# A change to a kernel

A Trainium2 kernel in Tile for eight cores. Each change is traced through the code before it is run; then its result is given, and at the end why.

## The inputs

From the reference program:

~~~python
D_MODEL = 1024
BATCH = 1
SEQ = 512
DEPTH = 1
CHUNK = 64
EPS = 1e-6
LRU_WIDTH = D_MODEL
LRU_HEADS = 8
LRU_HEAD_DIM = LRU_WIDTH // LRU_HEADS
LRU_CONV = 4
LRU_C = 8.0
CONV_WIDTH = D_MODEL
CONV_GROUPS = 8
CONV_K = 3
N_BRANCHES = 2
IN_COLS = 2 * LRU_WIDTH + 3 * CONV_WIDTH + N_BRANCHES * D_MODEL
PEER_HEADS = 8
PEER_NKEYS = 128
PEER_N = PEER_NKEYS * PEER_NKEYS
PEER_DKEY = 256
PEER_HALF = PEER_DKEY // 2
PEER_TOPK = 16
PEER_BLOCK = 128
kernel_name = "hybrid_rglru_shortconv_peer"
_drawn_inputs = setup_float32
def setup_float32(seed: int = 0) -> dict:
    key = jax.random.key(0)
    ks = jax.random.split(key, 20)
    f = jnp.float32
    L = DEPTH
    def nrm(k, shape, scale):
        return jax.random.normal(k, shape, f) * scale
    x = nrm(ks[0], (BATCH, SEQ, D_MODEL), 1.0)
    norm1_g = 1.0 + nrm(ks[1], (L, D_MODEL), 0.02)
    w_in = nrm(ks[2], (L, D_MODEL, IN_COLS), D_MODEL ** -0.5)
    conv_a_w = nrm(ks[3], (L, LRU_CONV, LRU_WIDTH), LRU_CONV ** -0.5)
    conv_a_b = nrm(ks[4], (L, LRU_WIDTH), 0.01)
    w_a = nrm(ks[5], (L, LRU_HEADS, LRU_HEAD_DIM, LRU_HEAD_DIM), LRU_HEAD_DIM ** -0.5)
    b_a = nrm(ks[6], (L, LRU_WIDTH), 0.01)
    w_x = nrm(ks[7], (L, LRU_HEADS, LRU_HEAD_DIM, LRU_HEAD_DIM), LRU_HEAD_DIM ** -0.5)
    b_x = nrm(ks[8], (L, LRU_WIDTH), 0.01)
    a_init = jax.random.uniform(ks[9], (L, LRU_WIDTH), f, 0.9, 0.999)
    sig = a_init ** (1.0 / LRU_C)
    lru_lambda = jnp.log(sig) - jnp.log1p(-sig)
    conv_b_w = nrm(ks[10], (L, CONV_K, CONV_WIDTH), CONV_K ** -0.5)
    w_out = nrm(ks[11], (L, D_MODEL, D_MODEL), D_MODEL ** -0.5)
    norm2_g = 1.0 + nrm(ks[12], (L, D_MODEL), 0.02)
    peer_wq = nrm(ks[13], (L, D_MODEL, PEER_HEADS * PEER_DKEY), D_MODEL ** -0.5)
    peer_subkeys = nrm(ks[14], (L, PEER_HEADS, 2, PEER_NKEYS, PEER_HALF), PEER_HALF ** -0.5)
    peer_u = nrm(ks[15], (L, PEER_N, D_MODEL), D_MODEL ** -0.5)
    peer_v = nrm(ks[16], (L, PEER_N, D_MODEL), PEER_HEADS ** -0.5)
    final_g = 1.0 + nrm(ks[17], (D_MODEL,), 0.02)
    return {"x": x, "norm1_g": norm1_g, "w_in": w_in, "conv_a_w": conv_a_w, "conv_a_b": conv_a_b,
            "w_a": w_a, "b_a": b_a, "w_x": w_x, "b_x": b_x, "lru_lambda": lru_lambda,
            "conv_b_w": conv_b_w, "w_out": w_out, "norm2_g": norm2_g, "peer_wq": peer_wq,
            "peer_subkeys": peer_subkeys, "peer_u": peer_u, "peer_v": peer_v, "final_g": final_g}
def setup_float32(seed=0):
    import zlib
    import numpy as np
    out = dict(_drawn_inputs(seed))
    spreads = {}
    factors = {'b_a': 51.297, 'b_x': 38.198, 'final_g': 8.238}
    for name, (base, spread) in spreads.items():
        noise = np.random.default_rng([zlib.crc32(name.encode()), seed]).standard_normal(out[name].shape)
        drawn = base * np.exp(spread * noise) if base else spread * noise
        out[name] = __import__('jax').numpy.asarray(drawn.astype(out[name].dtype))
    for name, factor in factors.items():
        out[name] = (out[name] * factor).astype(out[name].dtype)
    return out
def setup_inputs():
    return {k: jnp.asarray(v).astype(jnp.bfloat16) for k, v in setup_float32(0).items()}
~~~

## The kernel

This version passes the check below.

~~~python
from concourse import mybir
import concourse.bass as bass
from concourse.masks import make_identity
BF = mybir.dt.bfloat16
F32 = mybir.dt.float32
U32 = mybir.dt.uint32
A = mybir.AluOpType
AF = mybir.ActivationFunctionType
AX = mybir.AxisListType
GROUPS = [list(range(8))]
EPS = 1e-6
def input_shard_spec():
    a = ("core_a", "core_b", "hbm")
    return {
        "conv_a_w": (None, None, a),
        "conv_a_b": (None, a),
        "w_a": (None, a, None, None),
        "b_a": (None, a),
        "w_x": (None, a, None, None),
        "b_x": (None, a),
        "lru_lambda": (None, a),
        "conv_b_w": (None, None, a),
        "peer_wq": (None, None, a),
        "peer_subkeys": (None, a, None, None, None),
        "peer_u": (None, a, None),
        "peer_v": (None, a, None),
    }
def kernel(tc, ins, outs):
    nc = tc.nc
    pid = nc.sync.partition_id()
    out = outs[0][0]
    E = mybir.EngineType
    with tc.sbuf_pool(name="sb", bufs=1) as sb, tc.psum_pool(name="ps", bufs=1) as ps:
        mgr = [sb.tile([128, 8, 32], BF, name=f"mgr{h}") for h in range(2)]
        xall = [sb.tile([128, 8, 8, 32], BF, name=f"xall{h}") for h in range(2)]
        pk = [sb.tile([128, 96], BF, name=f"pk{h}") for h in range(2)]
        gt = [sb.tile([128, 8, 256], BF, name=f"gt{m}") for m in range(4)]
        orx = [sb.tile([64, 8, 256], BF, name=f"orx{m}") for m in range(3)]
        orl = [sb.tile([128, n], BF, name=f"orl{d}") for d, n in enumerate((512, 384, 128))]
        fin = [sb.tile([128, 1024], BF, name=f"fin{m}") for m in range(3)]
        fil = [sb.tile([128, 512], BF, name=f"fil{d}") for d in range(2)]
        shared = [t[:] for t in mgr + xall + pk + gt + orx + orl + fin + fil]
        with tc.collective(replica_groups=GROUPS, shared_outs=shared, sems=21) as cc:
            sems = list(cc.sems)
            def send(dst, src, **how):
                sem = sems.pop(0)
                inc = cc.remote_dma_broadcast_einops(dst, src, remote_sem=sem, **how)
                cc.wait_inc(sem, inc, acquire=[dst])
            K = dict(tc=tc, nc=nc, ins=ins, out=out, sb=sb, ps=ps, pid=pid, send=send, mgr=mgr,
                     xall=xall, pk=pk, gt=gt, orx=orx, orl=orl, fin=fin, fil=fil)
            with tc.manual_schedule(engines={E.PE, E.DVE, E.Activation, E.SP, E.Pool}):
                with tc.sbuf_pool(name="arena", bufs=1) as arena:
                    body(arena=arena, **K)
def rstd(nc, r, ms, nhalf, eps=EPS):
    nc.gpsimd.tensor_scalar(out=r, in0=ms, scalar1=eps, scalar2=None, op0=A.add)
    nc.gpsimd.tensor_tensor(out=r, in0=r, in1=nhalf[0 : r.shape[0], 0:1], op=A.pow)
class At:
    def __init__(self, arena, offset):
        self.arena, self.offset = arena, offset
    def tile(self, shape, dtype, name, bufs=1):
        n = {BF: 2, F32: 4, U32: 4}[dtype]
        for s in shape[1:]:
            n *= s
        n = (n + 31) // 32 * 32
        if not hasattr(self, "seen"):
            self.seen = {}
        if name not in self.seen:
            self.seen[name] = self.offset
            self.offset += n * bufs
        return self.arena.tile(shape, dtype, name=name, bufs=bufs, offset=self.seen[name])
def body(*, tc, nc, ins, out, sb, arena, ps, pid, send, mgr, xall, pk, gt, orx, orl, fin, fil):
    V, S, T, P = nc.vector, nc.scalar, nc.tensor, nc.gpsimd
    ld = nc.sync.dma_start
    a_x, a_w, a_v, ea = At(arena, 0), At(arena, 16384), At(arena, 30720), At(arena, 63488)
    def mm_tile(name="mm", bufs=4):
        return ps.tile([128, 512], F32, name=name, bufs=bufs)
    def tp_tile():
        return ps.tile([128, 8, 128], BF, name="tp", bufs=2)
    lam = ea.tile([1, 128], BF, name="lam")
    nc.scalar.dma_start(out=lam[:], in_=ins["lru_lambda"][:, :])
    a_g = At(arena, 47104)
    g1 = a_g.tile([128, 1024], BF, name="g1")
    nc.scalar.dma_start(out=g1[:], in_=ins["norm1_g"][0:1, :].broadcast_to([128, 1024]))
    rows = ea.tile([10, 128], BF, name="rows")
    nhalf = sb.tile([128, 1], F32, name="nhalf")
    P.memset(nhalf[:], -0.5)
    P.dma_start(out=rows[0:4], in_=ins["conv_a_w"][0])
    P.dma_start(out=rows[7:10], in_=ins["conv_b_w"][0])
    x = a_x.tile([128, 4, 1024], BF, name="x")
    xsrc = ins["x"][0].rearrange("(m p) d -> m p d", p=128)
    win = a_w.tile([128, 8, 7, 128], BF, name="win")
    wsrc = ins["w_in"][0].rearrange("(k p) (s c) -> s p k c", p=128, s=7)
    def ld_x(m):
        ld(out=x[:, m], in_=xsrc[m])
    def ld_w(s):
        ld(out=win[:, :, s], in_=wsrc[s][:, :, bass.ds(pid * 128, 128)])
    ld_x(0)
    ld_x(1)
    ld_w(0)
    ld_w(1)
    ld(out=rows[4:5], in_=ins["conv_a_b"][:, :])
    ld(out=rows[5:6], in_=ins["b_a"][:, :])
    ld(out=rows[6:7], in_=ins["b_x"][:, :])
    ld_x(2)
    wa = ea.tile([128, 2, 128], BF, name="wa")
    ld(out=wa[:, 0], in_=ins["w_a"][0, 0])
    ld(out=wa[:, 1], in_=ins["w_x"][0, 0])
    ld_x(3)
    for s in (4, 2, 3, 5, 6):
        ld_w(s)
    xo = ea.tile([64, 1024], BF, name="xo")
    for m in range(4):
        ld(out=xo[m * 16 : m * 16 + 16], in_=ins["x"][0][bass.ds(pid * 16 + m * 128, 16), :])
    g2T = sb.tile([128, 4, 2], BF, name="g2T")
    g2src = ins["norm2_g"][0].rearrange("(b k j r) -> b j k r", b=4, k=4, r=2)
    for b in range(4):
        nc.gpsimd.dma_start(out=g2T[b * 32 : b * 32 + 32], in_=g2src[b])
    wop = a_v.tile([128, 8, 4, 128, 2], BF, name="wop")
    wo_src = ins["w_out"][0].rearrange("(k p) d -> p k d", p=128)
    a_wo = At(arena, 0), At(arena, 55296)
    wout = []
    for q in range(4):
        wout.append(a_wo[q // 2].tile([128, 2, 1024], BF, name=f"wout{q // 2}", bufs=2))
        ld(out=wout[q][:], in_=wo_src[:, 2 * q : 2 * q + 2])
    usrc = ins["peer_u"][0].rearrange("(n i) (b c) -> b i n c", i=32, b=4)
    ur = {}
    def ld_u(e):
        ur[e] = a_v.tile([128, 8, 256], BF, name="ur", bufs=4)
        for b in range(4):
            ld(out=ur[e][b * 32 : b * 32 + 32], in_=usrc[b][:, 8 * e : 8 * e + 8])
    wq = sb.tile([128, 8, 256], BF, name="wq")
    sk = ea.tile([128, 2, 128], BF, name="sk")
    seen = sb.tile([1, 8], BF, name="seen")
    def hold(ap):
        ld(out=seen[:], in_=ap)
    ident = sb.tile([128, 128], BF, name="ident")
    make_identity(nc, ident[:])
    onesb = sb.tile([128, 128], BF, name="onesb")
    V.memset(onesb[:], 1.0)
    onesf = sb.tile([32, 128], F32, name="onesf")
    V.memset(onesf[:], 1.0)
    xap = ea.tile([128, 515], BF, name="xap")
    V.memset(xap[:, 0:3], 0.0)
    cvp = ea.tile([128, 514], BF, name="cvp")
    V.memset(cvp[:, 0:2], 0.0)
    wt = mm_tile("va", 2)
    def warm_up(n):
        for _ in range(n):
            T.matmul(wt[:, 0:128], lhsT=onesb[:], rhs=onesb[:], start=True, stop=True)
    warm_up(18)
    lt = mm_tile()
    T.matmul(lt[:, 0:1], lhsT=lam[:], rhs=onesb[0:1, 0:1], start=True, stop=True)
    sp = ea.tile([128, 1], F32, name="sp")
    S.activation(sp[:], lt[:, 0:1], AF.Softplus, scale=-1.0)
    c4 = ea.tile([128, 1], F32, name="c4")
    V.tensor_scalar(out=c4[:], in0=sp[:], scalar1=-4.0, scalar2=None, op0=A.mult)
    warm_up(28)
    warm = ea.tile([128, 1], F32, name="warm")
    ss = ea.tile([128, 4], F32, name="ss")
    mse = ea.tile([128, 4], F32, name="mse")
    xT = a_x.tile([128, 8, 512], BF, name="xT")
    junk = a_g.tile([128, 1024], BF, name="junk")
    xn, r1 = {}, {}
    def squares(m):
        S.activation(junk[:], x[:, m], AF.Square, scale=1.0 / 32, accum_out=ss[:, m : m + 1])
        r1[m] = mse[:, m : m + 1]
        rstd(nc, r1[m], ss[:, m : m + 1], nhalf)
    def gain(m):
        xn[m] = ea.tile([128, 1024], BF, name="xn", bufs=2)
        V.tensor_tensor(out=xn[m][:], in0=x[:, m], in1=g1[:], op=A.mult)
    def scale(m):
        for d in (0, 512):
            V.tensor_scalar(out=xn[m][:, d : d + 512], in0=xn[m][:, d : d + 512],
                            scalar1=r1[m], scalar2=None, op0=A.mult)
    flipped = {}
    def flip(m, eng):
        tp = flipped[m] = tp_tile()
        for k in range(8):
            T.transpose(tp[:, k], xn[m][:, k * 128 : k * 128 + 128], ident[:])
        if eng is not None:
            flip_out(m, eng)
    def flip_half(m, d, eng):
        dst = xT[:, d : d + 4, m * 128 : m * 128 + 128]
        (V.tensor_copy if eng is V else S.copy)(dst, flipped[m][:, d : d + 4])
    def flip_out(m, eng):
        flip_half(m, 0, eng)
        flip_half(m, 4, eng)
    def proj(s, h, acc):
        for k in range(8):
            T.matmul(acc, lhsT=win[:, k, s], rhs=xT[:, k, h * 256 : h * 256 + 256], start=k == 0,
                     stop=k == 7)
    def f32t(name):
        return ea.tile([128, 256], F32, name=name, bufs=1)
    def bft(name):
        return ea.tile([128, 256], BF, name=name, bufs=1)
    vec = sb.tile([128, 10], F32, name="vec")
    hb = ea.tile([128, 2], F32, name="hb")
    dg = ea.tile([128, 7, 128], BF, name="dg")
    def diag(*cols):
        for q, col in cols:
            V.tensor_scalar(out=dg[:, q], in0=ident[:], scalar1=vec[:, col : col + 1],
                            scalar2=None, op0=A.mult)
    def vectors():
        vt = tp_tile()
        T.transpose(vt[:, 0, 0:10], rows[:], ident[0:10, 0:10])
        V.tensor_copy(vec[:], vt[:, 0, 0:10])
        diag((0, 0), (1, 1), (2, 2), (3, 3))
        P.tensor_scalar(out=hb[:], in0=vec[:, 5:7], scalar1=0.5, scalar2=None, op0=A.mult)
    hh = ea.tile([128, 512], F32, name="hh")
    W = [dict() for _ in range(2)]
    def lru_conv(h):
        w, c = W[h], h * 256
        acc = mm_tile()
        for q in range(4):
            T.matmul(acc[:, 0:256], lhsT=dg[:, q], rhs=xap[:, c + q : c + q + 256], start=q == 0,
                     stop=q == 3)
        w["xc"] = bft(f"xc{h}")
        S.activation(w["xc"][:], acc[:, 0:256], AF.Identity, bias=vec[:, 4:5])
    def lru_gates(h):
        lru_gates_mm(h)
        lru_gates_dve(h)
    def lru_gates_mm(h):
        w = W[h]
        acc = mm_tile()
        for q in range(2):
            T.matmul(acc[:, q * 256 : q * 256 + 256], lhsT=wa[:, q], rhs=w["xc"][:], start=True,
                     stop=True)
        w["tr"], w["ti"] = f32t(f"tr{h}"), f32t(f"ti{h}")
        S.activation(w["tr"][:], acc[:, 0:256], AF.Tanh, scale=0.5, bias=hb[:, 0:1])
        w["tl"], w["al"] = f32t(f"tl{h}"), f32t(f"al{h}")
        S.activation(w["tl"][:], w["tr"][:], AF.Tanh, scale=c4[:], bias=c4[:])
        S.activation(w["al"][:], w["tr"][:], AF.Exp, scale=c4[:], bias=c4[:])
        S.activation(w["ti"][:], acc[:, 256:512], AF.Tanh, scale=0.5, bias=hb[:, 1:2])
    def lru_gates_dve(h):
        w = W[h]
        w["a2"] = f32t(f"a2{h}")
        V.tensor_tensor(out=w["a2"][:], in0=w["al"][:], in1=w["al"][:], op=A.mult)
        V.scalar_tensor_tensor(out=w["a2"][:], in0=w["a2"][:], scalar=1.0, in1=w["tl"][:],
                               op0=A.add, op1=A.mult)
        w["ix"] = f32t(f"ix{h}")
        V.scalar_tensor_tensor(out=w["ix"][:], in0=w["ti"][:], scalar=1.0, in1=w["xc"][:],
                               op0=A.add, op1=A.mult)
    def lru_root(h):
        w = W[h]
        w["sq"] = f32t(f"sq{h}")
        S.activation(w["sq"][:], w["a2"][:], AF.Sqrt, scale=-1.0)
    def lru_scan(h):
        w, c = W[h], h * 256
        V.scalar_tensor_tensor(out=w["ix"][:], in0=w["sq"][:], scalar=0.25, in1=w["ix"][:],
                               op0=A.mult, op1=A.mult)
        V.tensor_tensor_scan(hh[:, c : c + 256], w["al"][:], w["ix"][:],
                             0.0 if h == 0 else hh[:, c - 1 : c], A.mult, A.add)
    pga = ps.tile([128, 512], F32, name="va", bufs=2)
    def gate_in(h):
        w, c = W[h], h * 256
        proj(1, h, pga[:, c : c + 256])
    def gate_poly(h):
        w, c = W[h], h * 256
        w["g3"], w["th"], w["ga"] = f32t(f"g3{h}"), f32t(f"th{h}"), f32t(f"ga{h}")
        V.tensor_copy(w["ga"][:], pga[:, c : c + 256])
        V.tensor_tensor(out=w["g3"][:], in0=w["ga"][:], in1=w["ga"][:], op=A.mult)
        V.tensor_scalar(out=w["g3"][:], in0=w["g3"][:], scalar1=0.044715, scalar2=1.0, op0=A.mult,
                        op1=A.add)
        V.tensor_tensor(out=w["g3"][:], in0=w["g3"][:], in1=w["ga"][:], op=A.mult)
    def gate_tanh(h):
        w = W[h]
        S.activation(w["th"][:], w["g3"][:], AF.Tanh, scale=0.7978845608028654)
    def gate_out(h):
        w = W[h]
        V.scalar_tensor_tensor(out=w["g3"][:], in0=w["th"][:], scalar=1.0, in1=w["ga"][:],
                               op0=A.add, op1=A.mult)
    def xa_in(h):
        acc = mm_tile()
        proj(0, h, acc[:, 0:256])
        S.copy(xap[:, 3 + h * 256 : 259 + h * 256], acc[:, 0:256])
    def cv_in(h):
        cv_in_c(h)
        cv_in_v(h)
    def cv_in_c(h):
        w, c = W[h], h * 256
        acc = mm_tile()
        proj(4, h, acc[:, 0:256])
        w["cb"] = bft(f"cb{h}")
        S.copy(w["cb"][:], acc[:, 0:256])
    def cv_in_v(h):
        w, c = W[h], h * 256
        acc = mm_tile()
        proj(2, h, acc[:, 0:256])
        V.tensor_tensor(out=cvp[:, 2 + c : 258 + c], in0=acc[:, 0:256], in1=w["cb"][:], op=A.mult)
    def cv_conv(h):
        w, c = W[h], h * 256
        w["py"] = mm_tile("va", 2) if h == 0 else mm_tile()
        for q in range(3):
            T.matmul(w["py"][:, 0:256], lhsT=dg[:, 4 + q], rhs=cvp[:, c + q : c + q + 256],
                     start=q == 0, stop=q == 2)
    def cv_out(h):
        w = W[h]
        acc = mm_tile()
        proj(3, h, acc[:, 0:256])
        w["bb"] = bft(f"bb{h}")
        S.copy(w["bb"][:], acc[:, 0:256])
        w["yb"] = f32t(f"yb{h}")
    def cv_mul(h):
        w = W[h]
        V.tensor_tensor(out=w["yb"][:], in0=w["py"][:, 0:256], in1=w["bb"][:], op=A.mult)
    def sig(h, s):
        w = W[h]
        acc = mm_tile()
        proj(s, h, acc[:, 0:256])
        w[s] = f32t(f"sg{s}{h}")
        S.activation(w[s][:], acc[:, 0:256], AF.Tanh, scale=0.5)
    def merge_a(h):
        w = W[h]
        V.scalar_tensor_tensor(out=w["g3"][:], in0=w[5][:], scalar=1.0, in1=w["g3"][:], op0=A.add,
                               op1=A.mult)
    def merge_h(h):
        w, c = W[h], h * 256
        V.tensor_tensor(out=w["g3"][:], in0=w["g3"][:], in1=hh[:, c : c + 256], op=A.mult)
    def merge(h):
        w, c = W[h], h * 256
        V.scalar_tensor_tensor(out=w["yb"][:], in0=w[6][:], scalar=1.0, in1=w["yb"][:], op0=A.add,
                               op1=A.mult)
        mg = ea.tile([128, 8, 32], BF, name="mg", bufs=2)
        V.tensor_tensor(out=mg[:].rearrange("p s (m i) -> p m s i", m=2),
                        in0=w["g3"][:].rearrange("p (m s i) -> p m s i", m=2, s=8),
                        in1=w["yb"][:].rearrange("p (m s i) -> p m s i", m=2, s=8), op=A.add)
        send(mgr[h][:], mg[:], rearrange="R p S f -> S p R f")
        hold(mg[0:1, 0, 0:8])
    uT = sb.tile([128, 4, 16, 128, 2], BF, name="uT")
    def uflip(e):
        src = ur[e // 2][:, e % 2 * 4 : e % 2 * 4 + 4].rearrange("p n c -> p (n c)").bitcast(U32)
        V.transpose(
            out=uT[:, :, e].rearrange("p k n r -> p k (n r)").bitcast(U32).rearrange(
                "p k (n i) -> p k n i", i=32),
            in_=src.rearrange("p (n k j) -> p k n j", n=4, k=4))
    skT = sb.tile([128, 2, 128], BF, name="skT")
    def kflip():
        tp = tp_tile()
        for hf in range(2):
            T.transpose(tp[:, hf], sk[:, hf], ident[:])
        V.tensor_copy(skT[:], tp[:, 0:2])
    xoT = ea.tile([128, 8, 64], BF, name="xoT")
    def oflip():
        tp = tp_tile()
        for k in range(8):
            for b in range(4):
                c = b * 256 + k // 2 * 64 + k % 2
                T.transpose(tp[b * 32 : b * 32 + 32, k, 0:64], xo[:, c : c + 63 : 2],
                            ident[0:64, 0:64])
        S.copy(xoT[:], tp[:, :, 0:64])
    hh2 = [sb.tile([128, 8, 32], BF, name=f"hh2{h}") for h in range(2)]
    g2b = g2T[:].rearrange("p k r -> p (k r)").unsqueeze(2).broadcast_to([128, 8, 32])
    def wo_mm(h):
        w = W[h]
        acc = mm_tile()
        w["wo"] = acc[:, 0:256].rearrange("p (k t) -> p k t", t=32)
        for r in range(8):
            for k in range(8):
                T.matmul(w["wo"][:, k], lhsT=wop[:, r, k // 2, :, k % 2], rhs=mgr[h][:, r],
                         start=(r, k) == (0, 0), stop=r == 7, skip_group_check=True)
    def wo_order(eng, r):
        eng.tensor_copy(wop[:, r].rearrange("p k (b j) r -> p k b (j r)", b=4),
                        wout[r // 2][:, r % 2].rearrange("p (b k c) -> p k b c", b=4, k=4))
    a_ns = At(arena, 0), At(arena, 8192)
    def norm2(h):
        w = W[h]
        hT = a_ns[h].tile([128, 8, 32], F32, name=f"hT{h}")
        V.scalar_tensor_tensor(out=hT[:], in0=w["wo"], scalar=0.5,
                               in1=xoT[:, :, h * 32 : h * 32 + 32], op0=A.mult, op1=A.add)
        hsq = a_ns[h].tile([128, 8, 32], BF, name=f"hsq{h}")
        V.tensor_tensor(out=hsq[:], in0=hT[:], in1=hT[:], op=A.mult)
        hg = a_ns[h].tile([128, 8, 32], F32, name=f"hg{h}")
        V.tensor_tensor(out=hg[:], in0=hT[:], in1=g2b, op=A.mult)
        w["hT"], w["hsq"], w["hg"] = hT, hsq, hg
    def norm2_sum(h, inside):
        w = W[h]
        hT, hsq = w["hT"], w["hsq"]
        sm = mm_tile()
        for k in range(8):
            T.matmul(sm[0:32, 0:1], lhsT=hsq[:, k], rhs=onesb[:, 0:1], start=k == 0, stop=k == 7)
        ms2 = a_ns[h].tile([32, 2], F32, name=f"ms2{h}")
        V.tensor_scalar(out=ms2[:, 0:1], in0=sm[0:32, 0:1], scalar1=1.0 / 1024, scalar2=None,
                        op0=A.mult)
        r2 = ms2[:, 1:2]
        rstd(nc, r2, ms2[:, 0:1], nhalf)
        inside()
        dr = a_ns[h].tile([32, 32], F32, name=f"dr{h}")
        V.tensor_scalar(out=dr[:], in0=ident[0:32, 0:32], scalar1=r2, scalar2=None,
                        op0=A.mult)
        w["dr"] = dr
    def norm2_out(h):
        w = W[h]
        hT, hg, dr = w["hT"], w["hg"], w["dr"]
        bc = mm_tile()
        T.matmul(bc[:, 0:32], lhsT=onesf[:], rhs=dr[:], start=True, stop=True)
        xs = a_ns[h].tile([128, 8, 32], BF, name=f"xs{h}")
        V.tensor_tensor(out=xs[:], in0=hg[:],
                        in1=bc[:, 0:32].unsqueeze(1).broadcast_to([128, 8, 32]), op=A.mult)
        send(xall[h][:].rearrange("p r k f -> p r (k f)"), xs[:].rearrange("p k f -> p (k f)"),
             repeat="R p f -> S p R f")
        hold(xs[0:1, 0, 0:8])
        P.tensor_copy(hh2[h][:], hT[:])
    qT = [sb.tile([128, 2, 2, 128], BF, name=f"qT{h}") for h in range(2)]
    def query(h):
        acc = mm_tile()
        for hf in range(2):
            o = acc[:, hf * 256 : hf * 256 + 256]
            for k in range(8):
                T.matmul(o, lhsT=wq[:, k, hf * 128 : hf * 128 + 128], rhs=xall[h][:, :, k, :],
                         start=k == 0, stop=k == 7)
        for hf in range(2):
            o = acc[:, hf * 256 : hf * 256 + 256]
            S.copy(qT[h][:, hf].rearrange("p m (r i) -> p m r i", i=16),
                   o.rearrange("p (r m i) -> p m r i", r=8, m=2))
    def scores(h):
        sc = mm_tile()[:].rearrange("p (m f n) -> p m f n", m=2, f=2)
        for m in range(2):
            for hf in range(2):
                T.matmul(sc[:, m, hf], lhsT=qT[h][:, hf, m], rhs=skT[:, hf], start=True, stop=True)
        return sc
    a_k = At(arena, 16384)
    def best16(rows):
        for s, t, x, rest in rows:
            V.max(t[:, 0:8], s)
        for s, t, x, rest in rows:
            V.match_replace(rest[:], t[:, 0:8], s, -3.0e38)
        for s, t, x, rest in rows:
            V.max_index(x[:, 0:8], t[:, 0:8], s)
        for s, t, x, rest in rows:
            V.max(t[:, 8:16], rest[:])
        for s, t, x, rest in rows:
            V.max_index(x[:, 8:16], t[:, 8:16], rest[:])
    def topk(h, sc):
        top = sb.tile([128, 2, 2, 16], F32, name="top", bufs=2)
        idx = sb.tile([128, 2, 2, 16], U32, name="idx", bufs=2)
        rows = [(sc[:, m, f], top[:, m, f], idx[:, m, f],
                 a_k.tile([128, 128], F32, name=f"rest{m}{f}")) for m in range(2)
                for f in range(2)]
        best16(rows)
        return top, idx
    SLOTS = (0, 0, 1, 16), (16, 1, 3, 8), (40, 4, 4, 4), (56, 8, 8, 1)
    first = sb.tile([128, 16, 16], BF, name="first")
    dd = sb.tile([128, 2, 2, 16], BF, name="dd")
    idp = sb.tile([128, 2, 17], BF, name="idp")
    def slot_tables():
        last = 0
        for lo, a0, na, nb in SLOTS:
            P.iota(first[:, a0 : a0 + na], [[nb, na], [0, 16]], base=lo, channel_multiplier=0,
                   allow_small_or_imprecise_dtypes=True)
            P.memset(dd[:, :, 1, a0 : a0 + 1], float(lo - last))
            if na > 1:
                P.memset(dd[:, :, 1, a0 + 1 : a0 + na], float(nb))
            last = lo + (na - 1) * nb
        P.memset(idp[:, :, 0:1], 0.0)
    def topk_pairs(top, idx):
        cand = sb.tile([128, 2, 64], F32, name="cand", bufs=1)
        for lo, a0, na, nb in SLOTS:
            sh = [128, 2, na, nb]
            V.tensor_tensor(
                out=cand[:, :, lo : lo + na * nb].rearrange("p m (a b) -> p m a b", b=nb),
                in0=top[:, :, 0, a0 : a0 + na].unsqueeze(3).broadcast_to(sh),
                in1=top[:, :, 1, 0:nb].unsqueeze(2).broadcast_to(sh), op=A.add)
        best = sb.tile([128, 2, 16], F32, name="best", bufs=1)
        pos = sb.tile([128, 2, 16], U32, name="pos", bufs=1)
        best16([(cand[:, m], best[:, m], pos[:, m],
                 a_k.tile([128, 128], F32, name=f"rest{m}0")[:, 0:64]) for m in range(2)])
        sh = [128, 2, 16]
        dl = sb.tile(sh, F32, name="dl", bufs=1)
        V.tensor_tensor(out=dl[:], in0=best[:], in1=best[:, :, 0:1].broadcast_to(sh),
                        op=A.subtract)
        th = sb.tile(sh, F32, name="th", bufs=1)
        return dict(dl=dl, th=th, pos=pos, idx=idx)
    def topk_exp(w):
        S.activation(w["th"][:], w["dl"][:], AF.Tanh, scale=0.5)
    def topk_codes(w):
        sh, pos, idx, th = [128, 2, 16], w["pos"], w["idx"], w["th"]
        ijg = sb.tile([128, 2, 3, 16], BF, name="ijg", bufs=2)
        V.tensor_copy(idp[:, :, 1:17], idx[:, :, 0])
        ib = sb.tile(sh, BF, name="ib", bufs=1)
        V.tensor_copy(ib[:], idx[:, :, 1])
        posb = sb.tile(sh, BF, name="posb", bufs=1)
        V.tensor_copy(posb[:], pos[:])
        V.tensor_tensor(out=dd[:, :, 0], in0=idp[:, :, 1:17], in1=idp[:, :, 0:16], op=A.subtract)
        ge = a_k.tile([128, 2, 16, 16], BF, name="ge")
        prd = a_k.tile([128, 2, 2, 16, 16], BF, name="prd")
        V.tensor_tensor(out=ge[:], in0=posb[:].unsqueeze(2).broadcast_to([128, 2, 16, 16]),
                        in1=first[:].unsqueeze(1).broadcast_to([128, 2, 16, 16]), op=A.is_ge)
        for m in range(2):
            V.tensor_tensor(out=prd[:, m], in0=ge[:, m].unsqueeze(1).broadcast_to([128, 2, 16, 16]),
                            in1=dd[:, m].unsqueeze(3).broadcast_to([128, 2, 16, 16]), op=A.mult)
        ab = sb.tile([128, 2, 2, 16], F32, name="ab", bufs=1)
        V.tensor_reduce(out=ab[:].rearrange("p m c k -> p (m c) k"),
                        in_=prd[:].rearrange("p m c a k -> p (m c) k a"), axis=AX.X, op=A.add)
        V.tensor_tensor(out=posb[:], in0=posb[:], in1=ab[:, :, 1], op=A.subtract)
        V.tensor_copy(ijg[:, :, 0], ab[:, :, 0])
        V.tensor_tensor(out=ge[:], in0=posb[:].unsqueeze(2).broadcast_to([128, 2, 16, 16]),
                        in1=iot[:, 0:16].unsqueeze(1).broadcast_to([128, 2, 16, 16]),
                        op=A.is_equal)
        V.tensor_tensor(out=ge[:], in0=ge[:], in1=ib[:].unsqueeze(3).broadcast_to([128, 2, 16, 16]),
                        op=A.mult)
        with nc.allow_low_precision(reason="one index below 128"):
            V.tensor_reduce(out=ijg[:, :, 1], in_=ge[:].rearrange("p m b k -> p m k b"), axis=AX.X,
                            op=A.add)
        den = sb.tile(sh, F32, name="den", bufs=1)
        V.tensor_scalar(out=den[:], in0=th[:], scalar1=-1.0, scalar2=1.0, op0=A.mult, op1=A.add)
        rden = sb.tile(sh, F32, name="rden", bufs=1)
        V.reciprocal(rden[:], den[:])
        ex = sb.tile(sh, F32, name="ex", bufs=1)
        V.scalar_tensor_tensor(out=ex[:], in0=th[:], scalar=1.0, in1=rden[:], op0=A.add,
                               op1=A.mult)
        zz = sb.tile([128, 2], F32, name="zz", bufs=1)
        V.tensor_reduce(out=zz[:], in_=ex[:], axis=AX.X, op=A.add)
        rz = sb.tile([128, 2], F32, name="rz", bufs=1)
        V.reciprocal(rz[:], zz[:])
        V.tensor_tensor(out=ijg[:, :, 2], in0=ex[:], in1=rz[:].unsqueeze(2).broadcast_to(sh),
                        op=A.mult)
        return ijg
    def picks(h, ijg):
        tq = tp_tile()
        for m in range(2):
            T.transpose(tq[0:48, m], ijg[:, m].rearrange("p c k -> p (c k)"), ident[:])
        psd = sb.tile([48, 8, 2, 16], BF, name="psd", bufs=2)
        S.copy(psd[:].rearrange("p s m i -> p m s i"),
               tq[0:48, 0:2].rearrange("p m (s i) -> p m s i", i=16))
        if h == 0:
            hold(psd[0:1, 0, 0, 0:8])
        send(pk[h][:], psd[:].rearrange("p s m i -> p s (m i)"),
             rearrange="R (c k) S f -> S (R k) (c f)", sizes={"c": 3})
    la = At(arena, 63488)
    onehot = {}
    def gates(m):
        ijg = pk[m // 2][:].rearrange("p (c m i) -> p c m i", m=2, c=3)[:, :, m % 2]
        bc = lambda c: ijg[:, c].unsqueeze(1).broadcast_to([128, 128, 16])
        oa = la.tile([128, 128, 16], BF, name="oa", bufs=2)
        ob = la.tile([128, 128, 16], BF, name="ob", bufs=2)
        V.tensor_tensor(out=ob[:], in0=iot[:], in1=bc(1), op=A.is_equal)
        V.tensor_tensor(out=oa[:], in0=iot[:], in1=bc(0), op=A.is_equal)
        (P if m % 2 else V).tensor_tensor(out=oa[:], in0=oa[:], in1=bc(2), op=A.mult)
        onehot[m] = oa, ob
    gss = {}
    def gmat(m, qs=range(4)):
        oa, ob = onehot[m]
        if m not in gss:
            gss[m] = la.tile([128, 8, 16, 16], BF, name="gs", bufs=2)
        gs = gss[m]
        for q in qs:
            gp = mm_tile()[:].rearrange("p (t i) -> p t i", t=4)
            for t in range(4):
                T.matmul(gp[:, t], lhsT=ob[:, :, 4 * q + t], rhs=oa[:, :, 4 * q + t],
                         start=True, stop=True)
            S.copy(gs[:, :, :, 4 * q : 4 * q + 4].rearrange("p s i t -> p t (s i)"), gp)
        if qs[-1] == 3:
            send(gt[m][:], gs[:].rearrange("p s i t -> p s (i t)"),
                 rearrange="R p S f -> S p R f")
    act = [At(arena, 8192 * h).tile([128, 16, 256], BF, name=f"act{h}") for h in range(2)]
    def ublock(h, e):
        acc = mm_tile()
        for q in range(2):
            for k in range(8):
                T.matmul(acc[:, q * 256 : q * 256 + 256], lhsT=uT[:, k // 2, e + q, :, k % 2],
                         rhs=xall[h][:, :, k, :], start=k == 0, stop=k == 7)
        S.activation(act[h][:, e : e + 2].rearrange("p e t -> p (e t)"), acc[:],
                     AF.Gelu_apprx_tanh)
    hps = {}
    def gated(m):
        hp = la.tile([128, 16, 128], BF, name="hp", bufs=3)
        V.tensor_tensor(
            out=hp[:].rearrange("p e (r i) -> p e r i", i=16),
            in0=act[m // 2][:].rearrange("p e (r m i) -> p e r m i", r=8, m=2)[:, :, :, m % 2],
            in1=gt[m][:].rearrange("p r (e i) -> p e r i", i=16), op=A.mult)
        hps[m] = hp
    def vblock(m, inside):
        hp = hps[m]
        os = la.tile([128, 1024], BF, name="os", bufs=2)
        acc = [mm_tile("va", 2) if m % 2 == 0 else mm_tile() for _ in range(2)]
        for e in range(16):
            for d in range(2):
                T.matmul(acc[d][:], lhsT=hp[:, e], rhs=v[e // 8][:, e % 8, d * 512 : d * 512 + 512],
                         start=e == 0, stop=e == 15)
            inside(e)
        S.copy(os[:, 0:512], acc[0][:])
        V.tensor_copy(os[:, 512:1024], acc[1][:])
        send(orx[m][:], os[:], rearrange="R (S i) (c f) -> S (c i) R f", sizes={"c": 4})
    PARTS = (0, 512), (512, 384), (896, 128)
    def vblock_last(m, inside):
        hp = hps[m]
        os = la.tile([128, 1024], BF, name="os", bufs=2)
        for d, (c, n) in enumerate(PARTS):
            acc = mm_tile()
            for e in range(16):
                T.matmul(acc[:, 0:n], lhsT=hp[:, e], rhs=v[e // 8][:, e % 8, c : c + n],
                         start=e == 0, stop=e == 15)
                inside(d, e)
            S.copy(os[:, c : c + n], acc[:, 0:n])
            send(orl[d][:], os[:, c : c + n], rearrange="R (S i) f -> S (R i) f")
        hold(os[0:1, 1016:1024])
    ys = {}
    a_y = At(arena, 16384)
    def resid(m, d):
        if m not in ys:
            ys[m] = [mm_tile() for _ in range(2)]
        c = m % 2 * 16
        for k in range(8):
            o = ys[m][d][0:16].rearrange("p (b k j r) -> p k r b j", b=2, k=4, r=2)[:, k // 2, k % 2]
            T.matmul(o, lhsT=hh2[m // 2][:, k, c : c + 16],
                     rhs=ident[:, d * 64 : d * 64 + 64], start=k == 0, stop=False,
                     skip_group_check=True)
    fin_t = {}
    def fin_sum(m, d):
        if d == 0:
            fin_t[m] = (a_y.tile([16, 1024], BF, name="yo"), a_y.tile([16, 1024], F32, name="yg"),
                        la.tile([16, 5], F32, name="s3"), a_y.tile([16, 512], BF, name="yj"))
        yo, yg, s3, yj = fin_t[m]
        c, n = PARTS[d]
        y = ys[m][c // 512][0:16, c % 512 : c % 512 + n]
        T.matmul(y, lhsT=sel[:], rhs=orl[d][:], start=False, stop=True, skip_group_check=True)
        S.activation(yj[:, 0:n], y, AF.Square, scale=1.0 / 32, accum_out=s3[:, d : d + 1])
        V.tensor_tensor(out=yg[:, c : c + n], in0=y, in1=gf[:, c : c + n], op=A.mult)
        if d == 1:
            P.tensor_scalar(out=s3[:, 3:4], in0=s3[:, 0:1], scalar1=s3[:, 1:2], scalar2=EPS,
                            op0=A.add, op1=A.add)
    def fin_out(m):
        yo, yg, s3, yj = fin_t[m]
        r3 = s3[:, 4:5]
        S.activation(r3, s3[:, 2:3], AF.Sqrt, bias=s3[:, 3:4])
        V.reciprocal(r3, r3)
        for a, b in (0, 512), (512, 640):
            V.tensor_scalar(out=yo[:, a:b], in0=yg[:, a:b], scalar1=r3, scalar2=None, op0=A.mult)
        S.activation(yo[:, 640:1024], yg[:, 640:1024], AF.Copy, scale=r3)
        for d in range(2):
            send(fil[d][:], yo[:, d * 512 : d * 512 + 512], repeat="R i f -> S (R i) f")
        for d in range(2):
            ld(out=out[m * 128 : m * 128 + 128, d * 512 : d * 512 + 512], in_=fil[d][:])
    hr = {}
    dummy = sb.tile([16, 1], F32, name="dummy")
    def hflip(h):
        ht = la.tile([128, 256], BF, name="ht", bufs=2)
        V.transpose(out=ht[:].rearrange("p (k j r) -> p k r j", k=4, r=2),
                    in_=hh2[h][:].rearrange("p (k r) t -> p k r t", r=2))
        for m in range(2 * h, 2 * h + 2):
            if m < 3:
                hr[m] = la.tile([64, 256], BF, name="hr", bufs=3)
                for c in range(4):
                    r = c * 32 + m % 2 * 16
                    ld(out=hr[m][c * 16 : c * 16 + 16], in_=ht[r : r + 16])
    def row_sum(m):
        y = a_y.tile([64, 256], F32, name="ry", bufs=2)
        V.tensor_reduce(out=y[:], in_=orx[m][:].rearrange("p r f -> p f r"), axis=AX.X, op=A.add)
        V.tensor_tensor(out=y[:], in0=y[:], in1=hr[m][:], op=A.add)
        yj = a_y.tile([64, 256], BF, name="rj", bufs=2)
        sq = la.tile([64, 3], F32, name="rsq", bufs=2)
        S.activation(yj[:], y[:], AF.Square, scale=1.0 / 32, accum_out=sq[:, 0:1])
        V.tensor_tensor(out=y[:], in0=y[:], in1=gfc[:], op=A.mult)
        fin_t[m] = y, sq
    def row_out(m):
        y, sq = fin_t[m]
        o = mm_tile()
        T.matmul(o[0:64, 0:1], lhsT=selc[:], rhs=sq[:, 0:1], start=True, stop=True)
        V.tensor_scalar(out=sq[:, 1:2], in0=o[0:64, 0:1], scalar1=EPS, scalar2=None, op0=A.add)
        P.tensor_tensor(out=sq[:, 2:3], in0=sq[:, 1:2], in1=nhalf[0:64], op=A.pow)
        yo = a_y.tile([64, 256], BF, name="ro", bufs=2)
        V.tensor_scalar(out=yo[:], in0=y[:], scalar1=sq[:, 2:3], scalar2=None, op0=A.mult)
        send(fin[m][:], yo[:], repeat="R (c i) f -> S (R i) (c f)", sizes={"c": 4})
        if m < 2:
            store(m)
    def store(m):
        ld(out=out[m * 128 : m * 128 + 128, :], in_=fin[m][:])
    squares(0)
    squares(1)
    S.activation(warm[:], sp[:], AF.Exp, scale=-1.0)
    gain(0)
    gain(1)
    scale(0)
    flip(0, None)
    scale(1)
    flip(1, None)
    for m in range(2):
        flip_half(m, 0, V)
        flip_half(m, 4, S)
    squares(2)
    xa_in(0)
    gain(2)
    vectors()
    gate_in(0)
    squares(3)
    scale(2)
    lru_conv(0)
    flip(2, None)
    gain(3)
    diag((4, 7), (5, 8), (6, 9))
    lru_gates_mm(0)
    iot = sb.tile([128, 128, 16], BF, name="iot")
    scale(3)
    P.iota(iot[:], [[1, 128], [0, 16]], base=0, channel_multiplier=0,
           allow_small_or_imprecise_dtypes=True)
    cv_in_c(0)
    gate_poly(0)
    gate_tanh(0)
    flip(3, None)
    lru_gates_dve(0)
    cv_in_v(0)
    flip_out(2, V)
    lru_root(0)
    cv_out(0)
    cv_conv(0)
    lru_scan(0)
    gate_out(0)
    flip_out(3, V)
    cv_mul(0)
    sig(0, 5)
    merge_a(0)
    merge_h(0)
    sig(0, 6)
    merge(0)
    xa_in(1)
    for r in range(4):
        wo_order(P, r)
    ld_u(0)
    ld_u(1)
    wqsrc = ins["peer_wq"][0].rearrange("(b k j r) c -> b j k (r c)", b=4, k=4, r=2)
    for b in range(4):
        ld(out=wq[b * 32 : b * 32 + 32].rearrange("p (k r) c -> p k (r c)", r=2), in_=wqsrc[b])
    ld(out=sk[:], in_=ins["peer_subkeys"][0, 0].rearrange("h n k -> n h k"))
    ld_u(2)
    ld_u(3)
    slot_tables()
    gate_in(1)
    gate_poly(1)
    lru_conv(1)
    cv_in_c(1)
    oflip()
    for r in range(4, 6):
        wo_order(V, r)
    cv_in_v(1)
    for r in range(6, 8):
        wo_order(V, r)
    wo_mm(0)
    norm2(0)
    lru_gates_mm(1)
    cv_out(1)
    norm2_sum(0, lambda: uflip(0))
    gate_tanh(1)
    cv_conv(1)
    sig(1, 5)
    uflip(1)
    norm2_out(0)
    lru_gates_dve(1)
    lru_root(1)
    sig(1, 6)
    kflip()
    uflip(2)
    query(0)
    lru_scan(1)
    gate_out(1)
    merge_a(1)
    merge_h(1)
    cv_mul(1)
    merge(1)
    uflip(3)
    sc0 = scores(0)
    ublock(0, 0)
    uflip(4)
    uflip(5)
    t0 = topk(0, sc0)
    ld_u(4)
    ld_u(5)
    ublock(0, 2)
    wo_mm(1)
    norm2(1)
    uflip(6)
    uflip(7)
    ublock(0, 4)
    w0 = topk_pairs(*t0)
    ld_u(6)
    ld_u(7)
    norm2_sum(1, lambda: uflip(8))
    ublock(0, 6)
    norm2_out(1)
    uflip(9)
    uflip(10)
    uflip(11)
    sel = sb.tile([128, 16], BF, name="sel")
    with nc.allow_low_precision(reason="0/1 sums are exact"):
        V.tensor_reduce(out=sel[:], in_=ident[:].rearrange("p (r i) -> p i r", i=16),
                        axis=AX.X, op=A.add)
    selc = sb.tile([64, 64], F32, name="selc")
    V.tensor_copy(selc[:].rearrange("p (c i) -> p c i", c=4),
                  sel[0:64].unsqueeze(1).broadcast_to([64, 4, 16]))
    ublock(0, 8)
    for e in range(12, 16):
        uflip(e)
    topk_exp(w0)
    v = [At(arena, 30720 + 16384 * n).tile([128, 8, 1024], BF, name=f"v{n}") for n in range(2)]
    vsrc = ins["peer_v"][0].rearrange("(e j) d -> j e d", j=128)
    def ld_v(e):
        ld(out=v[e // 8][:, e % 8 : e % 8 + 2], in_=vsrc[:, e : e + 2])
    hold(uT[0:1, 0, 15, 0:4].rearrange("p a b -> p (a b)"))
    for e in range(0, 8, 2):
        ld_v(e)
    ijg0 = topk_codes(w0)
    ublock(0, 10)
    query(1)
    sc1 = scores(1)
    t1 = topk(1, sc1)
    ublock(0, 12)
    w1 = topk_pairs(*t1)
    ublock(0, 14)
    picks(0, ijg0)
    topk_exp(w1)
    ijg1 = topk_codes(w1)
    for e in range(8, 16, 2):
        ld_v(e)
    gf = a_y.tile([16, 1024], BF, name="gf")
    ld(out=gf[:], in_=ins["final_g"][:].rearrange("(o d) -> o d", o=1).broadcast_to([16, 1024]))
    gfc = a_y.tile([64, 256], BF, name="gfc")
    for c in range(4):
        ld(out=gfc[c * 16 : c * 16 + 16],
           in_=ins["final_g"][c * 256 : c * 256 + 256].rearrange("(o d) -> o d", o=1).broadcast_to(
               [16, 256]))
    for p in range(8):
        ublock(1, 2 * p)
        if p == 0:
            gates(0)
            gates(1)
        if p == 2:
            picks(1, ijg1)
        if p == 3:
            hflip(0)
            hflip(1)
        if p >= 4:
            gmat(p // 2 - 2, range(p % 2 * 2, p % 2 * 2 + 2))
    gates(2)
    gated(0)
    gates(3)
    gated(1)
    def under_gates(e):
        if 4 <= e < 8:
            gmat(2, range(e - 4, e - 3))
        if e >= 12:
            gmat(3, range(e - 12, e - 11))
    vblock(0, under_gates)
    gated(2)
    def under_rows(m):
        def inside(e):
            if e == 3:
                row_sum(m)
            if e == 13:
                row_out(m)
        return inside
    vblock(1, under_rows(0))
    gated(3)
    vblock(2, under_rows(1))
    def under(d, e):
        if (d, e) == (0, 3):
            row_sum(2)
        if (d, e) == (1, 7):
            row_out(2)
        if (d, e) == (1, 8):
            S.activation(dummy[:], nhalf[0:16], AF.Sqrt, scale=-1.0)
        if (d, e) == (2, 8):
            resid(3, 0)
    vblock_last(3, under)
    store(2)
    fin_sum(3, 0)
    resid(3, 1)
    fin_sum(3, 1)
    fin_sum(3, 2)
    fin_out(3)
~~~

## The check

Each version is built for the chip and then run in the instruction-level simulator with its race detector on. The run must end, and the outputs must be finite and agree with the reference within bounds. A version can fail by a data race, a semaphore race, a deadlock, NaN or inf, wrong values, a read of memory that it has not written, or a refusal by the build. The simulator fills memory that was never written with NaN and refuses most reads of bytes that still belong to an earlier tile. Tile gives a tile its slot at its first write; tiles of one tag take their slots in the order in which the code first writes them, while other ready work may be reordered; a deadlock over slots is found when the kernel is built.

## Change 1, to the kernel above

~~~diff
--- before.py
+++ after.py
@@ -112,9 +112,6 @@
     for m in range(4):
         ld(out=xo[m * 16 : m * 16 + 16], in_=ins["x"][0][bass.ds(pid * 16 + m * 128, 16), :])
     g2T = sb.tile([128, 4, 2], BF, name="g2T")
-    g2src = ins["norm2_g"][0].rearrange("(b k j r) -> b j k r", b=4, k=4, r=2)
-    for b in range(4):
-        nc.gpsimd.dma_start(out=g2T[b * 32 : b * 32 + 32], in_=g2src[b])
     wop = a_v.tile([128, 8, 4, 128, 2], BF, name="wop")
     wo_src = ins["w_out"][0].rearrange("(k p) d -> p k d", p=128)
     a_wo = At(arena, 0), At(arena, 55296)
@@ -125,7 +122,7 @@
     usrc = ins["peer_u"][0].rearrange("(n i) (b c) -> b i n c", i=32, b=4)
     ur = {}
     def ld_u(e):
-        ur[e] = a_v.tile([128, 8, 256], BF, name="ur", bufs=4)
+        ur[e] = At(arena, 47104 + e % 4 * 4096).tile([128, 8, 256], BF, name=f"ur{e % 4}")
         for b in range(4):
             ld(out=ur[e][b * 32 : b * 32 + 32], in_=usrc[b][:, 8 * e : 8 * e + 8])
     wq = sb.tile([128, 8, 256], BF, name="wq")
@@ -445,7 +442,7 @@
     def slot_tables():
         last = 0
         for lo, a0, na, nb in SLOTS:
-            P.iota(first[:, a0 : a0 + na], [[nb, na], [0, 16]], base=lo, channel_multiplier=0,
+            P.iota(first[:, :, a0 : a0 + na], [[0, 16], [nb, na]], base=lo, channel_multiplier=0,
                    allow_small_or_imprecise_dtypes=True)
             P.memset(dd[:, :, 1, a0 : a0 + 1], float(lo - last))
             if na > 1:
@@ -483,14 +480,14 @@
         V.tensor_tensor(out=dd[:, :, 0], in0=idp[:, :, 1:17], in1=idp[:, :, 0:16], op=A.subtract)
         ge = a_k.tile([128, 2, 16, 16], BF, name="ge")
         prd = a_k.tile([128, 2, 2, 16, 16], BF, name="prd")
-        V.tensor_tensor(out=ge[:], in0=posb[:].unsqueeze(2).broadcast_to([128, 2, 16, 16]),
+        V.tensor_tensor(out=ge[:], in0=posb[:].unsqueeze(3).broadcast_to([128, 2, 16, 16]),
                         in1=first[:].unsqueeze(1).broadcast_to([128, 2, 16, 16]), op=A.is_ge)
         for m in range(2):
             V.tensor_tensor(out=prd[:, m], in0=ge[:, m].unsqueeze(1).broadcast_to([128, 2, 16, 16]),
-                            in1=dd[:, m].unsqueeze(3).broadcast_to([128, 2, 16, 16]), op=A.mult)
+                            in1=dd[:, m].unsqueeze(2).broadcast_to([128, 2, 16, 16]), op=A.mult)
         ab = sb.tile([128, 2, 2, 16], F32, name="ab", bufs=1)
         V.tensor_reduce(out=ab[:].rearrange("p m c k -> p (m c) k"),
-                        in_=prd[:].rearrange("p m c a k -> p (m c) k a"), axis=AX.X, op=A.add)
+                        in_=prd[:].rearrange("p m c k a -> p (m c) k a"), axis=AX.X, op=A.add)
         V.tensor_tensor(out=posb[:], in0=posb[:], in1=ab[:, :, 1], op=A.subtract)
         V.tensor_copy(ijg[:, :, 0], ab[:, :, 0])
         V.tensor_tensor(out=ge[:], in0=posb[:].unsqueeze(2).broadcast_to([128, 2, 16, 16]),
@@ -535,7 +532,7 @@
         ob = la.tile([128, 128, 16], BF, name="ob", bufs=2)
         V.tensor_tensor(out=ob[:], in0=iot[:], in1=bc(1), op=A.is_equal)
         V.tensor_tensor(out=oa[:], in0=iot[:], in1=bc(0), op=A.is_equal)
-        (P if m % 2 else V).tensor_tensor(out=oa[:], in0=oa[:], in1=bc(2), op=A.mult)
+        P.tensor_tensor(out=oa[:], in0=oa[:], in1=bc(2), op=A.mult)
         onehot[m] = oa, ob
     gss = {}
     def gmat(m, qs=range(4)):
@@ -713,6 +710,9 @@
     sig(0, 6)
     merge(0)
     xa_in(1)
+    g2src = ins["norm2_g"][0].rearrange("(b k j r) -> b j k r", b=4, k=4, r=2)
+    for b in range(4):
+        nc.gpsimd.dma_start(out=g2T[b * 32 : b * 32 + 32], in_=g2src[b])
     for r in range(4):
         wo_order(P, r)
     ld_u(0)
@@ -734,6 +734,13 @@
     cv_in_v(1)
     for r in range(6, 8):
         wo_order(V, r)
+    sel = sb.tile([128, 16], BF, name="sel")
+    with nc.allow_low_precision(reason="0/1 sums are exact"):
+        V.tensor_reduce(out=sel[:], in_=ident[:].rearrange("p (r i) -> p i r", i=16),
+                        axis=AX.X, op=A.add)
+    selc = sb.tile([64, 64], F32, name="selc")
+    V.tensor_copy(selc[:].rearrange("p (c i) -> p c i", c=4),
+                  sel[0:64].unsqueeze(1).broadcast_to([64, 4, 16]))
     wo_mm(0)
     norm2(0)
     lru_gates_mm(1)
@@ -757,8 +764,8 @@
     cv_mul(1)
     merge(1)
     uflip(3)
+    ublock(0, 0)
     sc0 = scores(0)
-    ublock(0, 0)
     uflip(4)
     uflip(5)
     t0 = topk(0, sc0)
@@ -766,50 +773,42 @@
     ld_u(5)
     ublock(0, 2)
     wo_mm(1)
-    norm2(1)
     uflip(6)
     uflip(7)
-    ublock(0, 4)
-    w0 = topk_pairs(*t0)
+    norm2(1)
     ld_u(6)
     ld_u(7)
+    ublock(0, 4)
     norm2_sum(1, lambda: uflip(8))
+    uflip(9)
     ublock(0, 6)
     norm2_out(1)
-    uflip(9)
-    uflip(10)
-    uflip(11)
-    sel = sb.tile([128, 16], BF, name="sel")
-    with nc.allow_low_precision(reason="0/1 sums are exact"):
-        V.tensor_reduce(out=sel[:], in_=ident[:].rearrange("p (r i) -> p i r", i=16),
-                        axis=AX.X, op=A.add)
-    selc = sb.tile([64, 64], F32, name="selc")
-    V.tensor_copy(selc[:].rearrange("p (c i) -> p c i", c=4),
-                  sel[0:64].unsqueeze(1).broadcast_to([64, 4, 16]))
+    for e in range(10, 16):
+        uflip(e)
     ublock(0, 8)
-    for e in range(12, 16):
-        uflip(e)
+    w0 = topk_pairs(*t0)
     topk_exp(w0)
     v = [At(arena, 30720 + 16384 * n).tile([128, 8, 1024], BF, name=f"v{n}") for n in range(2)]
     vsrc = ins["peer_v"][0].rearrange("(e j) d -> j e d", j=128)
     def ld_v(e):
         ld(out=v[e // 8][:, e % 8 : e % 8 + 2], in_=vsrc[:, e : e + 2])
-    hold(uT[0:1, 0, 15, 0:4].rearrange("p a b -> p (a b)"))
     for e in range(0, 8, 2):
         ld_v(e)
     ijg0 = topk_codes(w0)
     ublock(0, 10)
     query(1)
+    ublock(0, 12)
     sc1 = scores(1)
     t1 = topk(1, sc1)
-    ublock(0, 12)
-    w1 = topk_pairs(*t1)
     ublock(0, 14)
     picks(0, ijg0)
+    for e in range(8, 16, 2):
+        ld_v(e)
+    gates(0)
+    w1 = topk_pairs(*t1)
+    gates(1)
     topk_exp(w1)
     ijg1 = topk_codes(w1)
-    for e in range(8, 16, 2):
-        ld_v(e)
     gf = a_y.tile([16, 1024], BF, name="gf")
     ld(out=gf[:], in_=ins["final_g"][:].rearrange("(o d) -> o d", o=1).broadcast_to([16, 1024]))
     gfc = a_y.tile([64, 256], BF, name="gfc")
@@ -817,33 +816,32 @@
         ld(out=gfc[c * 16 : c * 16 + 16],
            in_=ins["final_g"][c * 256 : c * 256 + 256].rearrange("(o d) -> o d", o=1).broadcast_to(
                [16, 256]))
+    hflip(0)
+    hflip(1)
     for p in range(8):
         ublock(1, 2 * p)
-        if p == 0:
-            gates(0)
-            gates(1)
-        if p == 2:
+        if p in (5, 6):
+            gmat(0, range(2 * p - 10, 2 * p - 8))
+    gated(0)
+    def under_gates(e):
+        if e == 0:
             picks(1, ijg1)
-        if p == 3:
-            hflip(0)
-            hflip(1)
-        if p >= 4:
-            gmat(p // 2 - 2, range(p % 2 * 2, p % 2 * 2 + 2))
-    gates(2)
-    gated(0)
-    gates(3)
-    gated(1)
-    def under_gates(e):
-        if 4 <= e < 8:
-            gmat(2, range(e - 4, e - 3))
+            gates(2)
+        if 2 <= e < 6:
+            gmat(1, range(e - 2, e - 1))
+        if e == 6:
+            gated(1)
+            gates(3)
         if e >= 12:
-            gmat(3, range(e - 12, e - 11))
+            gmat(2, range(e - 12, e - 11))
     vblock(0, under_gates)
     gated(2)
     def under_rows(m):
         def inside(e):
             if e == 3:
                 row_sum(m)
+            if m == 0 and 6 <= e < 10:
+                gmat(3, range(e - 6, e - 5))
             if e == 13:
                 row_out(m)
         return inside
~~~

### Trace

1. Hunks in order.
- `g2T` loads move from the start to after `xa_in(1)` (Pool queue).
- `ur` becomes four one-slot tags `ur0..ur3` at 47104 + 4096·(e%4).
- `first`, `ge`, `prd` swap their k and a axes; the `ab` reduction follows.
- The gate product always runs on Pool (`oa`, `pk`).
- `sel`, `selc` are built earlier.
- `ublock(0, 0)` precedes `scores(0)`; `norm2(1)`, `topk_pairs`, `uflip` shift.
- `hold(uT...)` is gone; `ld_v(8..14)` and `gates(0/1)` move up.
- `hflip` moves ahead of the second ublock loop.
- `picks(1)`, `gates(2/3)`, `gated(1)`, `gmat(1..3)` go into `vblock(0)` and `vblock(1)` (tags `mm`, `oa`, `ob`, `gs`, `hp`, and the order of sends).

2. `g2T`. Its readers are the `hg` multiplies in `norm2(0)` and `norm2(1)`, through `g2b`. The four loads now stand before `norm2(0)`, each writes 32 partitions, and 4·32 = 128 covers the tile. `g2b` is only a view, so its early definition reads nothing.

3. `ur` bytes. `wop` is 8·4·128·2·2 = 16384 bytes at 30720, so the old four slots began at 47104, 4096 apart. The new offsets are 47104, 51200, 55296, 59392: the same bytes. Does each reload follow its predecessor's readers? `ld_u(4)` and `ld_u(5)` replace `ur[0]`, `ur[1]`, read by `uflip(0..3)`, traced earlier. `ld_u(6)` replaces `ur[2]`, read by `uflip(4)`, `uflip(5)`; `ld_u(7)` replaces `ur[3]`, read by `uflip(6)`, `uflip(7)`, now ahead of `norm2(1)`. All earlier in the code. `ur2` and `ur3` also lie over `wout[2]`, `wout[3]`, which `wo_order(V, 4..7)` reads later in the code. The load then waits on V for that release; V's copies need `wout` loads already ahead of it on SP, so no circle forms.

4. Top-k axes. `first[:, :, a0:a0+na]` has shape [128,16,na] and the pattern `[[0,16],[nb,na]]` gives lo + nb·a for every k. Slots (0,1), (1,3), (4,4), (8,8) fill a = 0..15, so no column is unwritten. `ge[p,m,k,a]` compares `posb.unsqueeze(3)` with `first`. `prd[:, m]` is [c,k,a]: `ge` gains c at axis 1, `dd[:, m].unsqueeze(2)` is [c,1,a]. The X reduction of `p (m c) k a` sums over a into F32 `ab`. Numeric trial: pos = 20 meets starts 0 and 16 only (the next is 24), so the start sum is 16 and b = 4, as intended. The second use of `ge` keeps layout [b,k] on both operands and in its reduction, rewriting all of it first.

5. Pool product. `P.tensor_tensor(out=oa[:], in0=oa[:], in1=bc(2))` has SBUF operands only, which Pool may use; the Trainium skill bars GpSimd from PSUM and none is here. V's write, Pool's product and PE's read of `oa` are tile accesses, and Tile generates their semaphores.

6. `sel` and `selc` need only `ident`, made at the start, and are read in `fin_sum` and `row_out`. The low-precision allowance moved with them.

7. First-half blocks. `ublock(0,e)` reads `uT` at e, e+1. For e=0 the flips 0,1 precede; e=4 needs 4,5 (before `topk(0)`); e=6 needs 6,7; e=8 needs 8 (inside `norm2_sum`) and 9; e=10..14 need 10..15, all issued before `ublock(0, 8)`. `act[0]` at 0..8192 lies on `hT0`..`xs0`; `norm2_out(0)` with its send, hold and Pool copy is traced earlier. `th`, `dl`, `pos` have one slot: `topk_codes(w0)` reads them before `topk_pairs(*t1)` writes again.

8. Removed `hold`. It was an SP load that waited for `uflip(15)`. Does `v0` need that? `v0` spans 30720..47104, exactly `wop`, last read by `wo_mm(1)`; the release of `wop` orders its first load. `v1` spans 47104..63488, the four `ur` slots; `ld_v(8)` stands after every uflip, and their releases guard it.

9. Early `gates(0)`. `oa` starts at 63488 and covers `ea` tiles. Last `ea` readers are `merge(1)`, `kflip`, and `norm2(1)` for `xoT`: all earlier. The name order in `la` remains oa, ob, ht, hr, gs, hp, os, rsq, s3, so its offsets do not move. V waits here for `pk[0]`, whose send hangs on `picks(0)` (PE, then ACT), with nothing behind V's wait among its inputs. `gf` over `a_k` is still loaded after `topk_codes(w1)`.

10. Two-slot tags. `gates(2)` needs the slot of `oa0`: `gmat(0)` ran at p=5 with q 0,1 and p=6 with q 2,3, where `qs[-1] == 3` sends. `gates(3)` at e=6 needs `oa1`: `gmat(1)` ran at e=2..5 with q=0..3. `gs` for m=2 reuses m=0's slot, for m=3 that of m=1, both sent. `hp` has three slots: 0,1,2, then `gated(3)` follows `vblock(0)`'s reads.

11. Waits across cores. At e=6 V waits in `gated(1)` for `gt[1]`; its senders need `gmat(1)`, issued on PE at e=2..5 and copied on ACT, with oa1 from V and Pool work done before. `gates(2)` waits for `pk[1]`, from `picks(1)` at e=0. `gated(2)` needs `gmat(2)` at e=12..15 of `vblock(0)`; `gated(3)` needs `gmat(3)` at e=6..9 of `vblock(1)`. Each producer stands ahead of its consumer. Sends total 2+2+2+4+3+3+3+2 = 21, matching `sems=21`.

12. PSUM inside `vblock(1)`. Its two `acc` tiles are `mm`, held until e=15, and `gmat(3)` now takes four further `mm` tiles there, plus `o` of `row_out(0)`. `mm` has four banks, so two remain. Could q=2 wait for an accumulator that PE cannot finish? Only if slots went round by strict rotation. Tile allocates from a free pool: q=0's bank returns once `S.copy(gs...)` has read it, so q=2 takes it, q=3 takes q=1's, and `o` a later one. ACT's copies do not wait on PE's later matmuls. `vblock(0)` keeps its accumulators in `va`, leaving `mm` free for `gmat(1)` and `gmat(2)`. Distinct tiles occupy distinct banks, so interleaved groups do not clear each other's bits.

13. Weighing. Axes agree, moved reads all have earlier writers, and the removed hold only delayed loads. The riskiest new access is `gmat(3, range(e - 6, e - 5))` under `vblock(1)`, with two of four `mm` banks pinned; it is closed by the `S.copy(gs...)` that returns each bank to the free pool. The forecast is a pass, with a slot deadlock there as the main remaining risk.

Verdict before the run: it passes the check (chance of passing: 77 in 100).

### Result

The version passed the check.

## Why change 1 passed

A near version deadlocked:

~~~text
concourse.bass_interp.DeadlockException: Deadlock detected!
Tile mm_1389 (needed by I-1390, InstMatmult from kernel.py::557) is waiting for a slot of tag 'mm' (without tag= or offset=, a tile's tag is its name) of pool 'ps' (bufs=4); all of that tag's slots are held by mm_1317, mm_1335, mm_1353, mm_1371.
Tile rest00_1245 (needed by I-1249, InstMatchReplace from kernel.py::423) is waiting for a slot of tag 'offset=16384 bytes=512 bufs=1 align_bytes=32' of pool 'arena' (bufs=1); live tiles on the bytes of that tag's free slots: gf_1226.
If the tiles on a line above must be live at the same time, raise bufs= for their tag or give some of them another tag.
[cut]
~~~

From that version to this one:

~~~diff
--- before.py
+++ after.py
@@ -805,4 +805,9 @@
     for e in range(8, 16, 2):
         ld_v(e)
+    gates(0)
+    w1 = topk_pairs(*t1)
+    gates(1)
+    topk_exp(w1)
+    ijg1 = topk_codes(w1)
     gf = a_y.tile([16, 1024], BF, name="gf")
     ld(out=gf[:], in_=ins["final_g"][:].rearrange("(o d) -> o d", o=1).broadcast_to([16, 1024]))
@@ -812,24 +817,20 @@
            in_=ins["final_g"][c * 256 : c * 256 + 256].rearrange("(o d) -> o d", o=1).broadcast_to(
                [16, 256]))
-    gates(0)
-    w1 = topk_pairs(*t1)
-    gates(1)
-    topk_exp(w1)
-    ijg1 = topk_codes(w1)
     hflip(0)
     hflip(1)
-    gated(0)
     for p in range(8):
         ublock(1, 2 * p)
         if p in (5, 6):
             gmat(0, range(2 * p - 10, 2 * p - 8))
+    gated(0)
     def under_gates(e):
         if e == 0:
             picks(1, ijg1)
             gates(2)
+        if 2 <= e < 6:
+            gmat(1, range(e - 2, e - 1))
+        if e == 6:
             gated(1)
             gates(3)
-        if 2 <= e < 6:
-            gmat(1, range(e - 2, e - 1))
         if e >= 12:
             gmat(2, range(e - 12, e - 11))
~~~

The tightest spot is offset 16384. `a_k` (`rest`, `ge`) and `a_y` (`gf`, `gfc`) share those bytes, and `gf` stays live until `fin_sum` reads it at the very end. It holds because `w1 = topk_pairs(*t1)` and `ijg1 = topk_codes(w1)` stand before `gf = a_y.tile(...)`, so the last `a_k` readers precede the first `gf` load. The passing kernel has that order too.

The near version placed `gates(0)` through `topk_codes(w1)` after the `gf` and `gfc` loads. Its message names it: `rest00_1245` waits while `gf_1226` is live on its bytes. V therefore stops in `topk_pairs`. ACT likely stops at `topk_exp(w1)`, which needs `dl`, ahead of the gelus of `ublock(1, ...)`. PE then fills `mm_1317`, `mm_1335`, `mm_1353`, `mm_1371` and cannot place `mm_1389`; the even spacing of 18 fits successive `ublock` calls (likely `p` = 0 to 4). `gf` is released only by `fin_sum`, which lies behind all of these, so the cycle closes.

The deciding rule, a tile gets bytes only once the live tile on them is released, comes from the message. The moves of `gated(0)` and `gated(1)` are not named by the message; their separate effect is not run. They mend a second fault that can be read from the code: `cc.wait_inc` in `send` only declares a coming count, and a read of `dst` waits for it only if it stands later in the code. The near version's `gated(0)` and `gated(1)` stood ahead of the sends in `gmat(0)` and `gmat(1)`, so their reads of `gt[0]` and `gt[1]` had no arrival to wait for.

On a chip. No chip run of this version is shown, and a pass in the simulator leaves that open.

The trace in hindsight. The forecast was right. The deciding point is the last sentence of step 9, "`gf` over `a_k` is still loaded after `topk_codes(w1)`": correct, and exactly what the near version lacked, though step 13 named the `mm` banks under `vblock(1)` as the riskiest place instead. Step 7 has a small false reading: "`topk_codes(w0)` reads them", of `th`, `dl`, `pos`. It reads `th` and `pos`; `dl` is read by `topk_exp(w0)`, also ahead of `topk_pairs(*t1)`, so the conclusion stands. The counts recheck: 21 sends, starts 0, 16, 24 for pos = 20, and the `ur`, `wop` and `v` byte ranges. The pass settles step 12's doubt about four `mm` slots for the build and the simulator.

To carry over. When a change moves work near tiles placed at explicit offsets, list the tiles sharing those bytes and check that no first write of one has to wait for a release of another that lies behind that write; otherwise in-order engines can stall.
